# A change to a kernel

A Trainium2 kernel in Tile. Each change is traced through the code before it is run; then its result is given, and at the end why.

## The inputs

From the reference program:

~~~python
D_MODEL = 1024
BATCH = 1
SEQ = 256
DEPTH = 1
CHUNK = 64
GMLP_BLOCK = 128
GMLP_GROUPS = 4
GMLP_WIDTH = D_MODEL
GMLP_GROUP_DIM = GMLP_WIDTH // GMLP_GROUPS
SB_HEADS = 16
SB_HEAD_DIM = 64
SB_WIDTH = SB_HEADS * SB_HEAD_DIM
SB_QBLOCK = 128
D_FF = 2816
N_BRANCHES = 2
D_IN = 2 * GMLP_WIDTH + 3 * SB_WIDTH + N_BRANCHES * D_MODEL
EPS = 1e-6
DEPTH_2 = 2
N_HEADS = 16
HEAD_DIM = D_MODEL // N_HEADS
D_FF_2 = 4 * D_MODEL
N_A_LAYERS = DEPTH_2 // 2
N_B_LAYERS = DEPTH_2 - N_A_LAYERS
MOBA_BLOCK = 256
MOBA_TOPK = 3
MOBA_Q_CHUNK = 16
FOX_Q_BLOCK = 128
RMS_EPS = 1e-6
NEG_INF = -1e30
_drawn_inputs = setup_inputs
def setup_inputs(seed=0):
    out = dict(first_inputs(seed))
    for name, value in second_inputs(seed + 1).items():
        if name != "x":
            out[name + "_2"] = value
    return out
def setup_inputs(seed=0):
    import zlib
    import numpy as np
    out = dict(_drawn_inputs(seed))
    spreads = {}
    factors = {'b_gate': 5.164,
     'gmlp_ln_g': 4.17,
     'gmlp_ln_b': 3.738,
     'ff2_norm': 2.975,
     'attn_norm_2': 8.0,
     'kv_norm_2': 8.0,
     'mlp_norm_2': 3.553,
     'final_norm_2': 2.854}
    for name, (base, spread) in spreads.items():
        noise = np.random.default_rng([zlib.crc32(name.encode()), seed]).standard_normal(out[name].shape)
        drawn = base * np.exp(spread * noise) if base else spread * noise
        out[name] = __import__('jax').numpy.asarray(drawn.astype(out[name].dtype))
    for name, factor in factors.items():
        out[name] = (out[name] * factor).astype(out[name].dtype)
    return out
~~~

## The kernel

This version passes the check below. Parts that the changes do not touch are left out, as marked.

~~~python
from contextlib import ExitStack
import concourse.bass as bass
import concourse.tile as tile
from concourse import mybir
from concourse._compat import with_exitstack
F32 = mybir.dt.float32
F32R = mybir.dt.float32r
BF = mybir.dt.bfloat16
I32 = mybir.dt.int32
AF = mybir.ActivationFunctionType
OP = mybir.AluOpType
AX = mybir.AxisListType
D = 1024
T = 256
DFF = 2816
DFF2 = 4096
EPS = 1e-6
NEG = -1e30
RAW = 6
HI = 5
LO = 4
class Group:
    def __init__(self, ring, srcs, ktiles, xin, tok=False, stagger=0, wide=False):
        self.ring, self.srcs, self.ktiles, self.xin = ring, srcs, ktiles, xin
        self.tok, self.stagger, self.wide = tok, stagger, wide
        self.width = sum(c for _, _, c in srcs)
        self.banks = self.width // (128 if wide else 256)
        self.kph = 1024 // self.width
        self.ps = None
# ... lines 30 to 38 left out
):
    nc = tc.nc
    V, S, PE = nc.vector, nc.scalar, nc.tensor
    consts = ctx.enter_context(tc.tile_pool(name="consts", bufs=1))
    raws = ctx.enter_context(tc.tile_pool(name="raws", bufs=RAW))
    whis = ctx.enter_context(tc.tile_pool(name="whis", bufs=HI))
    wlos = ctx.enter_context(tc.tile_pool(name="wlos", bufs=LO))
    big = ctx.enter_context(tc.tile_pool(name="big", bufs=1))
    tmps = ctx.enter_context(tc.tile_pool(name="tmps", bufs=9))
    smalls = ctx.enter_context(tc.tile_pool(name="smalls", bufs=4))
    psum = ctx.enter_context(tc.tile_pool(name="psum", bufs=4, space=bass.MemoryType.PSUM))
    ctx.enter_context(tc.manual_schedule())
    def slot(i, shape, dt=F32, name="slot"):
        return big.tile(shape, dt, name=f"{name}{i}", tag=f"s{i}")
    def temp(dt=F32, name="tmp"):
        return tmps.tile([128, 768], dt, name=name, tag="tmp")
    def bank(ring):
        return psum.tile([128, 512], F32, name=f"ps{ring}", tag=f"ps{ring}")
    def flip(ring):
        return {"A": "B", "B": "A"}[ring]
    def both(ap):
        return ap.rearrange("p a t -> p (a t)")
    def raw32(ap):
        return ap.bitcast(F32)
    def v2(ap):
        return ap.rearrange("p (a b) -> p a b", a=2)
    def bc2(ap):
        return ap[:, None, :].to_broadcast([128, 2, T])
    halves, units, events, before, between = [], [], {}, {}, {}
    def at(u, fn, *a):
        events.setdefault(int(u), []).append((fn, a))
    def pre(u, fn, *a):
        before.setdefault(int(u), []).append((fn, a))
    def mid(u, fn, *a):
        between.setdefault(int(u), []).append((fn, a))
    def add(g):
        g.u0 = len(units)
        hs = []
        for k0 in range(0, g.ktiles, g.kph):
            hs.append(len(halves))
            halves.append((g, k0))
        n = len(hs) - g.stagger
        units.extend((g, [h]) for h in hs[:n])
        if g.stagger:
            units.append((g, hs[n:]))
        g.u1 = len(units) - 1
        return g
    raw_t, hi_t, lo_t = {}, {}, {}
    state = {"hi": 0, "lo": 0, "dma": 0}
    def issue_dma():
        h = state["dma"]
        if h >= len(halves):
            return
        state["dma"] += 1
        g, k0 = halves[h]
        t = raws.tile([128, g.kph, g.width], F32, name="raw", tag="raw")
        raw_t[h] = t
        off = 0
        for ap, c0, cols in g.srcs:
            ld = ap.shape[1]
            nc.sync.dma_start(
                t[:, :, off:off + cols],
                bass.AP(tensor=ap.tensor, offset=ap.offset + k0 * 128 * ld + c0,
                        ap=[[ld, 128], [128 * ld, g.kph], [1, cols]]))
            off += cols
    def split_hi(n):
        while state["hi"] <= min(n, len(halves) - 1):
            h = state["hi"]
            state["hi"] += 1
            hi_t[h] = whis.tile([128, 1024], F32R, name="whi", tag="whi")
            S.activation(hi_t[h], raw_t[h].rearrange("p k c -> p (k c)"), AF.Copy)
    def split_lo(n):
        while state["lo"] <= min(n, len(halves) - 1):
            h = state["lo"]
            state["lo"] += 1
            lo_t[h] = wlos.tile([128, 1024], F32R, name="wlo", tag="wlo")
            V.tensor_sub(lo_t[h], raw_t.pop(h).rearrange("p k c -> p (k c)"), raw32(hi_t[h]))
            issue_dma()
    def unit_mm(u):
        g, hs = units[u]
        if g.ps is None:
            g.ps = [bank(g.ring) for _ in range(g.banks)]
            g.started = [False] * g.banks
        seq = [(h, kl) for h in hs for kl in range(g.kph)]
        def mm(b, dst, lhsT, rhs, stop):
            PE.matmul(dst, lhsT, rhs, start=not g.started[b], stop=stop, skip_group_check=True)
            g.started[b] = True
        def ws(h, kl, b, parts=(0, 1, 2)):
            k = halves[h][1] + kl
            last = k == g.ktiles - 1
            if g.wide:
                col = kl * g.width + b * 128
                wh, wl = hi_t[h][:, col:col + 128], lo_t[h][:, col:col + 128]
                x = g.xin(k, b)
                if len(parts) == 3:
                    mm(b, g.ps[b][:, :T], wl, x[:, 0, :], False)
                    mm(b, g.ps[b], wh, both(x), last)
                for i in parts if len(parts) == 1 else ():
                    mm(b, g.ps[b][:, T:] if i == 1 else g.ps[b][:, :T], wl if i == 2 else wh,
                       x[:, int(i == 1), :], False)
                return
            for j in range(2):
                nt = 2 * b + j
                col = kl * g.width + nt * 128
                wh, wl = hi_t[h][:, col:col + 128], lo_t[h][:, col:col + 128]
                x = g.xin(k, nt)
                dst = g.ps[b][:, j * T:(j + 1) * T]
                for i in parts:
                    mm(b, dst, wl if i == 2 else wh, x[:, int(i == 1), :], last and j == 1 and i == 2)
        def tsm(h, kl, tok, chs):
            k = halves[h][1] + kl
            last = k == g.ktiles - 1
            nch = g.width // 512
            xh, xl = (g.xin(k, 0)[:, i, tok * 128:(tok + 1) * 128] for i in range(2))
            for ch in chs:
                col = kl * g.width + ch * 512
                b = tok * nch + ch
                mm(b, g.ps[b], xh, hi_t[h][:, col:col + 512], False)
                mm(b, g.ps[b], xh, lo_t[h][:, col:col + 512], False)
            for ch in chs:
                col = kl * g.width + ch * 512
                b = tok * nch + ch
                mm(b, g.ps[b], xl, hi_t[h][:, col:col + 512], last)
        if g.tok:
            nch = g.width // 512
            if len(hs) > 1:
                for b in range(g.banks):
                    for h, kl in seq:
                        tsm(h, kl, b // nch, (b % nch,))
            else:
                for h, kl in seq:
                    for tok in range(2):
                        tsm(h, kl, tok, range(nch))
        elif len(hs) > 1:
            for b in range(g.banks):
                for h, kl in seq:
                    ws(h, kl, b)
        elif u < 2:
            for b in range(g.banks):
                for i in range(3):
                    for h, kl in seq:
                        ws(h, kl, b, (i,))
        else:
            for h, kl in seq:
                for b in range(g.banks):
                    ws(h, kl, b)
    gains0 = tmps.tile([128, 768], F32, name="gains0", tag="tmp")
    V.memset(gains0[:, :128], 0.0)
    jp = consts.tile([128, 128], I32)
    nc.gpsimd.iota(jp, pattern=[[1, 128]], base=0, channel_multiplier=-1)
    ident = consts.tile([128, 128], F32)
    V.tensor_scalar(ident, jp, 0.0, None, op0=OP.is_equal)
    x_in = slot(0, [128, 2, D], name="xin")
    gains = consts.tile([128, 128], F32)
    V.memset(gains, 0.0)
    def rows(ap, r, n, dst=gains):
        nc.sync.dma_start(dst[r:r + n, :128], bass.AP(tensor=ap.tensor, offset=ap.offset, ap=[[128, n], [1, 128]]))
    def load_x(c0, cols):
        for t in range(2):
            nc.sync.dma_start(
                x_in[:, t, c0:c0 + cols],
                bass.AP(tensor=x.tensor, offset=x.offset + t * 128 * D + c0, ap=[[D, 128], [1, cols]]))
    load_x(0, 256)
    rows(ff1_norm, 0, 8, gains0)
    G_FF1, G_MIX, G_FF2, G_FIN, G_AT, G_KV, G_MLP, G_BG = 0, 8, 16, 24, 32, 48, 56, 72
    bs_bc = consts.tile([128, 4, 128], F32)
    w_s = consts.tile([128, 4, 128], F32)
    wf_raw = consts.tile([128, 8, 16], F32)
    bf_col = consts.tile([16, 1], F32)
    def load_consts():
        rows(mix_norm, G_MIX, 8)
        rows(ff2_norm, G_FF2, 8)
        rows(final_norm, G_FIN, 8)
        rows(attn_norm_2, G_AT, 16)
        rows(kv_norm_2, G_KV, 8)
        rows(mlp_norm_2, G_MLP, 16)
        rows(b_gate, G_BG, 16)
        for dst, ap, pat in (
                (w_s, gmlp_w_s, [[128, 128], [128 * 128, 4], [1, 128]]),
                (bs_bc, gmlp_b_s, [[0, 128], [128, 4], [1, 128]]),
                (wf_raw, w_f_2, [[16, 128], [128 * 16, 8], [1, 16]]),
                (bf_col, b_f_2, [[1, 16], [1, 1]])):
            nc.sync.dma_start(dst, bass.AP(tensor=ap.tensor, offset=ap.offset, ap=pat))
    gcol = consts.tile([128, 128], F32)
    gfa = consts.tile([128, 8], F32)
    ones = consts.tile([128, 128], F32)
    V.memset(ones, 1.0)
    eps = consts.tile([128, 1], F32)
    V.memset(eps, EPS)
    one = ones[:, 0:1]
    eps2 = consts.tile([128, 1], F32)
    V.memset(eps2, EPS * EPS)
    xT = consts.tile([128, 8, T], F32)
    identb = consts.tile([128, 128], BF)
    maskS = consts.tile([128, 2, 128], BF)
    maskF = consts.tile([128, 256], BF)
    tri = consts.tile([128, 128], F32R)
    nones = consts.tile([128, 128], F32R)
    dist = consts.tile([128, 384], F32)
    maskA = consts.tile([128, 384], F32)
    wmT = consts.tile([128, 4, 128], F32)
    def late_consts():
        V.tensor_copy(identb, ident)
        for j in range(2):
            V.tensor_scalar(maskS[:, j, :], jp, 0.0, NEG, op0=OP.is_le, op1=OP.mult)
            V.tensor_scalar(maskF[:, j * 128:(j + 1) * 128], jp, 0.0, NEG, op0=OP.is_gt, op1=OP.mult)
        V.tensor_scalar(tri, jp, 0.0, -1.0, op0=OP.is_le, op1=OP.mult)
        V.tensor_scalar(nones, ones, -1.0, None, op0=OP.mult)
        V.tensor_scalar(dist[:, 256:384], jp, -1.0, None, op0=OP.mult)
        V.tensor_copy(dist[:, 128:256], dist[:, 256:384])
        V.tensor_scalar(dist[:, 0:128], dist[:, 256:384], 128.0, None, op0=OP.add)
        V.memset(maskA[:, 0:128], 0.0)
        V.tensor_scalar(maskA[:, 128:256], jp, 0.0, NEG, op0=OP.is_gt, op1=OP.mult)
        V.tensor_scalar(maskA[:, 256:384], jp, 0.0, NEG, op0=OP.is_gt, op1=OP.mult)
    def w_s_prep(ring):
        p = bank(ring)
        for g in range(4):
            PE.transpose(p[:, g * 128:(g + 1) * 128], w_s[:, g, :], ident)
        V.tensor_copy(wmT, p.rearrange("p (g t) -> p g t", g=4))
        V.memset(wmT[64:128, :, 0:64], 0.0)
    def hn_tile():
        return [big.tile([128, 8, 2, T], F32R, name="hn", tag="hn")]
    def part(ts, k, i, n=1):
        per = 8 // len(ts) if len(ts) == 1 else 4
        v = ts[k // per][:, k % per:k % per + n, i, :]
        return v if n > 1 else v[:, 0, :]
    def xpair(ts, k):
        per = 8 // len(ts) if len(ts) == 1 else 4
        return ts[k // per][:, k % per]
    def split(hi, lo, src):
        S.activation(hi, src, AF.Copy)
        V.tensor_sub(lo, src, raw32(hi))
    def second(g, p, name="gs"):
        t = v2(temp(name=name)[:, :512])
        for j in range(2):
            S.activation(t[:, j, :], g.ps[2 * p + j][:, T:], AF.Copy)
        return t
    def first(g, p, t):
        for j in range(2):
            V.tensor_add(t[:, j, :], g.ps[2 * p + j][:, :T], t[:, j, :])
    def splits(n0, outs, i):
        for k in (n0, n0 + 1):
            for ts, cols in outs:
                if i == 0:
                    S.activation(part(ts, k, 0), xT[:, k, :], AF.Copy, scale=cols[:, k:k + 1])
                else:
                    V.scalar_tensor_tensor(part(ts, k, 1), xT[:, k, :], cols[:, k:k + 1], raw32(part(ts, k, 0)),
                                           op0=OP.mult, op1=OP.subtract)
    def resid(g, b, alpha, outs):
        xb = xT[:, 2 * b:2 * b + 2, :]
        V.scalar_tensor_tensor(xb, v2(g.ps[b]), alpha, xb, op0=OP.mult, op1=OP.add)
        splits(2 * b, outs, 0)
        splits(2 * b, outs, 1)
    def resid_wide(u, g, p, n0, alpha, outs):
        t = second(g, p, "rs")
        xb = xT[:, n0:n0 + 2, :]
        def add_on():
            V.scalar_tensor_tensor(xb, t, alpha, xb, op0=OP.mult, op1=OP.add)
            for j in range(2):
                V.scalar_tensor_tensor(xb[:, j, :], g.ps[2 * p + j][:, :T], alpha, xb[:, j, :],
                                       op0=OP.mult, op1=OP.add)
        pre(u + 1, add_on)
        mid(u + 1, splits, n0, outs, 0)
        pre(u + 2, splits, n0, outs, 1)
    R = {}
    def squares(half, cols=None):
        sq = []
        for b in (2 * half, 2 * half + 1):
            t = temp(name="sq")
            if cols is None:
                S.activation(v2(t[:, :512]), xT[:, 2 * b:2 * b + 2, :], AF.Square)
            else:
                for j in range(2):
                    k = 2 * b + j
                    S.activation(t[:, j * T:(j + 1) * T], xT[:, k, :], AF.Square, scale=cols[:, k:k + 1])
            sq.append(t[:, :512])
        return sq
    def norm_at(u, ring, two=False, cols=False, u0=None, fring=None):
        n = 512 if two else T
        gains_of = (None, gcol[:, G_FIN:G_FIN + 8]) if two else (None,)
        def a0():
            R.clear()
            R["acc"] = smalls.tile([128, 2, T], F32, name="acc", tag="acc", bufs=1)
            R["half"] = []
            for c in gains_of:
                sq = squares(0, c)
                V.tensor_add(sq[0], sq[0], sq[1])
                R["half"].append(sq[0])
        def a1():
            R["sq"] = [squares(1, c) for c in gains_of]
        def b():
            for i, (h, sq) in enumerate(zip(R["half"], R["sq"])):
                V.tensor_add(sq[0], sq[0], sq[1])
                V.tensor_add(h, h, sq[0])
                V.tensor_add(R["acc"][:, i, :], h[:, :T], h[:, T:])
        def c():
            p = bank(ring)
            R["p"] = p
            PE.matmul(p[:, :n], ones, both(R["acc"])[:, :n], start=True, stop=True)
            r = smalls.tile([128, T], F32, name="rstd", tag="rstd", bufs=2)
            S.activation(r, p[:, :T], AF.Sqrt, bias=eps, scale=1.0 / D)
            R["r"] = r
        def d():
            r = R["r"]
            V.reciprocal(r, r)
            if not two:
                e(r)
        def d2():
            r = smalls.tile([128, T], F32, name="rstd2", tag="rstd", bufs=2)
            S.activation(r, R["p"][:, :T], AF.Copy, scale=EPS)
            V.tensor_add(r, r, R["p"][:, T:2 * T])
            S.activation(r, r, AF.Sqrt, bias=eps2, scale=1.0 / D)
            V.reciprocal(r, r)
            e(r)
        def d3(ks):
            for k in ks:
                V.scalar_tensor_tensor(xT[:, k, :], xT[:, k, :], gcol[:, G_FIN + k:G_FIN + k + 1], R["r"],
                                       op0=OP.mult, op1=OP.mult)
        def e(r):
            R["bc"] = r
            if cols:
                rq = smalls.tile([128, T], F32, name="rq", tag="rq", bufs=1)
                V.tensor_scalar(rq, r, 0.125, None, op0=OP.mult)
                R["q"] = rq
        def f():
            r = R["bc"]
            p = bank(fring or ring)
            for t in range(2):
                PE.transpose(p[:, t * 128:(t + 1) * 128], r[:, t * 128:(t + 1) * 128], ident)
            rc = smalls.tile([128, 2], F32, name="rcol", tag="rcol", bufs=2)
            V.tensor_copy(rc, p[:, :T].rearrange("p (t c) -> p t c", t=2)[:, :, 0])
            R["col"] = rc
        pre(u + 1 if u0 is None else u0, a0)
        pre(u + 2, a1)
        mid(u + 2, b)
        v = u + 4 if two else u + 3
        at(v, c)
        if two:
            pre(v + 1, d2)
            pre(v + 4, d)
            for i in range(4):
                pre(v + 5 + i, d3, (2 * i, 2 * i + 1))
        else:
            pre(v + 1, d)
        if cols:
            at(v + 3, f)
    def colsof(base, i=0):
        return gcol[:, base + 8 * i:base + 8 * i + 8]
    A, B = "A", "B"
    cur = {}
    def hn_in(k, nt):
        return xpair(cur["hn"], k)
    def fixed_in(name):
        def f(k, nt):
            ts = cur[name]
            assert (id(ts), k) in ready, (name, k)
            return xpair(ts, k)
        return f
    ready = set()
    def hidden(name, slots):
        def mk():
            cur[name] = [slot(i, [128, 4, 2, T], F32R, name=name) for i in slots]
        return mk
    def put_hidden(u, name, nt, src):
        ts = cur[name]
        def lo():
            V.tensor_sub(part(ts, nt, 1, 2), src, raw32(part(ts, nt, 0, 2)))
            ready.update((id(ts), nt + j) for j in range(2))
        S.activation(part(ts, nt, 0, 2), src, AF.Copy)
        pre(u + 1, lo)
    def ffn(ring, name, wg, wu, wd, slots):
        r, lead = ring, None
        for i in range(DFF // 256):
            g = add(Group(r, [(wg, 256 * i, 256), (wu, 256 * i, 256)], 8, hn_in, wide=True))
            if lead is None:
                lead = g
                at(g.u0, hidden(name, slots))
                norm_at(g.u0, flip(r), u0=None if g.u0 else 2)
            def gate2(g=g):
                g.gate = second(g, 0, "gt")
            def gate1(g=g):
                first(g, 0, g.gate)
                V.tensor_mul(g.gate, g.gate, bc2(R["bc"]))
            def gate0(g=g):
                S.activation(g.gate, g.gate, AF.Silu)
                g.up = second(g, 1, "ut")
            def up1(g=g):
                first(g, 1, g.up)
                V.tensor_mul(g.up, g.up, bc2(R["bc"]))
                V.tensor_mul(g.up, g.up, g.gate)
            def up0(g=g, i=i):
                put_hidden(g.ev + 2, name, 2 * i, g.up)
            g.ev = max(g.u1, lead.u0 + 4)
            at(g.ev, gate2)
            pre(g.ev + 1, gate1)
            mid(g.ev + 1, gate0)
            pre(g.ev + 2, up1)
            mid(g.ev + 2, up0)
            r = flip(r)
        return down(r, wd, DFF // 128, fixed_in(name))
    def down(r, w, ktiles, xin, stagger=2):
        return [add(Group((r, flip(r))[i], [(w, 512 * i, 512)], ktiles, xin, stagger=i * stagger, wide=True))
                for i in range(2)]
    g1, u1, d1 = ff1_w_gate[0], ff1_w_up[0], ff1_w_down[0]
    ff1 = ffn(A, "ffa", g1, u1, d1, (1, 2, 3, 4, 5, 6))
    def resid_to(gs, alpha, bases, second=(8, 2)):
        outs = []
        def mk():
            cur["hn"] = hn_tile()
            outs.append((cur["hn"], bases[0]()))
        def mk2():
            if len(bases) > 1:
                cur["hn2"] = [slot(i, [128, 4, 2, T], F32R, name="kv") for i in second]
                outs.append((cur["hn2"], bases[1]()))
        at(gs[0].u1, mk)
        at(gs[0].u1, mk2)
        for i in range(4):
            if len(gs) > 1:
                g, p = gs[i // 2], i % 2
                u = g.u1 + p * (1 if g.stagger else 2)
                at(u, lambda u=u, g=g, p=p, i=i: resid_wide(u, g, p, 2 * i, alpha, outs))
            else:
                at(gs[0].u1 + i // 2, lambda i=i: resid(gs[0], i, alpha, outs))
    resid_to(ff1, 0.5, [lambda: colsof(G_MIX)])
    win = w_in[0]
    r = flip(ff1[1].ring)
    gates = []
    for i in range(4):
        gates.append(add(Group(r, [(win, 5120 + i * 512, 512)], 8, hn_in, wide=True)))
        r = flip(r)
    norm_at(gates[0].u0, flip(gates[0].ring), cols=True, fring=gates[0].ring)
    at(gates[0].u0 + 1, late_consts)
    at(gates[0].u0 + 1, w_s_prep, flip(gates[0].ring))
    lnp = {}
    def ln_load():
        lnp["t"] = slot(2, [128, 2, D], name="lnp")
        for i, ap in enumerate((gmlp_ln_g, gmlp_ln_b)):
            S.dma_start(lnp["t"][:, i, :], bass.AP(tensor=ap.tensor, offset=ap.offset, ap=[[0, 128], [1, D]]))
    at(gates[0].u0 + 3, ln_load)
    def gate_evac(u, g, q, p):
        i, nt = q // 2, 4 * (q % 2) + 2 * p
        if nt == 0:
            cur["gate", i] = slot((0, 7)[i], [128, 8, T], name="gate")
        t = second(g, p, "gl")
        def g1():
            first(g, p, t)
            V.tensor_mul(t, t, bc2(R["bc"]))
        def g0():
            for j in range(2):
                S.activation(cur["gate", i][:, nt + j, :], t[:, j, :], AF.Sigmoid,
                             bias=gcol[:, G_BG + 8 * i + nt + j:G_BG + 8 * i + nt + j + 1])
        pre(u + 1, g1)
        mid(u + 1, g0)
    for q, g in enumerate(gates):
        for p in range(2):
            u = max(g.u1, gates[0].u0 + 4) + p
            at(u, gate_evac, u, g, q, p)
    gv = add(Group(r, [(win, D, D)], 8, hn_in, tok=True))
    gu = []
    for i in range(2):
        r = flip(r)
        gu.append(add(Group(r, [(win, 512 * i, 512)], 8, hn_in, wide=True)))
    def gv_evac(b):
        if b == 0:
            cur["gv"] = slot(8, [128, 2, D], name="gv")
        t, ch = divmod(b, 2)
        S.activation(cur["gv"][:, t, ch * 512:(ch + 1) * 512], gv.ps[b], AF.Gelu, scale=R["col"][:, t:t + 1])
    def gu_evac(u, b):
        if b == 0:
            cur["u"] = slot(1, [128, 8, T], name="u")
        t = second(gu[b // 2], b % 2, "ul")
        def g1():
            first(gu[b // 2], b % 2, t)
            V.tensor_mul(t, t, bc2(R["bc"]))
        pre(u + 1, g1)
        mid(u + 1, S.activation, cur["u"][:, 2 * b:2 * b + 2, :], t, AF.Gelu)
    def ln_stats():
        mv = smalls.tile([128, 8, 2], F32, name="mv", tag="mv", bufs=1)
        for i in range(8):
            t, g = divmod(i, 4)
            st = smalls.tile([128, 6], F32, name="st", tag="st", bufs=4)
            V.bn_stats(st, cur["gv"][:, t, g * 256:(g + 1) * 256])
            V.bn_aggr(mv[:, i, :], st)
        rs = smalls.tile([128, 8], F32, name="lnr", tag="lnr", bufs=1)
        S.activation(rs, mv[:, :, 1], AF.Sqrt, bias=eps, scale=1.0)
        V.reciprocal(rs, rs)
        lnp["mv"], lnp["rs"] = mv, rs
    def ln_apply(hf, t):
        for g in (2 * hf, 2 * hf + 1):
            i = 4 * t + g
            xg = cur["gv"][:, t, g * 256:(g + 1) * 256]
            V.tensor_scalar(xg, xg, lnp["mv"][:, i, 0:1], lnp["rs"][:, i:i + 1],
                            op0=OP.subtract, op1=OP.mult)
        c = slice(hf * 512, (hf + 1) * 512)
        xt = cur["gv"][:, t, c]
        V.tensor_mul(xt, xt, lnp["t"][:, 0, c])
        V.tensor_add(xt, xt, lnp["t"][:, 1, c])
    SP = r
    def spatial_pe(b):
        p = cur["sp", b] = bank(SP)
        for j in range(2):
            ct = 2 * b + j
            for n in range(2):
                PE.matmul(p[:, (2 * j + n) * 128:(2 * j + n + 1) * 128],
                          cur["gv"][:, n, ct * 128:(ct + 1) * 128], wmT[:, b, :], start=True, stop=True)
    def spatial_evac(u, b):
        if b == 0:
            cur["ya"] = [slot(i, [128, 4, 2, T], F32R, name="ya") for i in (3, 4)]
        t = temp(name="sm")
        V.tensor_add(t[:, :512].rearrange("p (a b) -> p a b", a=4),
                     cur["sp", b].rearrange("p (a b) -> p a b", a=4),
                     bs_bc[:, b, None, :].to_broadcast([128, 4, 128]))
        V.tensor_mul(v2(t[:, :512]), v2(t[:, :512]), cur["u"][:, 2 * b:2 * b + 2, :])
        yh, yl = (part(cur["ya"], 2 * b, i, 2) for i in range(2))
        S.activation(yh, v2(t[:, :512]), AF.Copy)
        mid(u, V.tensor_sub, yl, v2(t[:, :512]), raw32(yh))
# ... lines 555 to 572 left out
        def b():
            for i in range(2):
                V.tensor_sub(qk[:, 2 * i + 1], ts[i], raw32(qk[:, 2 * i]))
            cur["qk", gi] = qk
        pre(u + 1, b)
    def v_evac(g, ch, s):
        if ch == 0:
            cur["v"] = slot(s, [128, 2, D], name="v")
        for t in range(2):
            S.activation(cur["v"][:, t, ch * 512:(ch + 1) * 512], g.ps[t], AF.Copy, scale=R["col"][:, t:t + 1])
    def qkv_groups(ring, wq, q0, wk, k0, wv, v0, kin, slots, vslot, wait=0):
        def xin(k, nt):
            return hn_in(k, nt) if nt < 2 else kin(k, nt)
        qs = []
        def qk(gi):
            g = add(Group(ring, [(wq, q0 + 256 * gi, 256), (wk, k0 + 256 * gi, 256)], 8, xin))
            g.ev = max(g.u1, qs[0].u0 + wait + gi if qs else g.u0 + wait)
            at(g.ev, qk_evac, g.ev, g, gi, slots)
            qs.append(g)
        def vg(ch):
            g = add(Group(ring, [(wv, v0 + 512 * ch, 512)], 8, kin, tok=True))
            at(g.u1, v_evac, g, ch, vslot)
            vs.append(g)
        vs = []
        qk(0)
        qk(1)
        vg(0)
        qk(2)
        vg(1)
        qk(3)
        return qs, vs
    def pair_units(qs, vs, step, lag, first=1):
        us = []
        for p in range(8):
            u = max(qs[p // 2].ev + 1, vs[p // 4].u1 + 1 - lag, qs[0].u0 + first)
            if us:
                u = max(u, us[-1] + step)
            us.append(u)
        return us
    def qk_of(p):
        qk = cur["qk", p // 2]
        return [qk[:, i, p % 2, :] for i in range(4)]
    def pv(u, p, w, O, name):
# ... lines 616 to 625 left out
        S.activation(part(ts, p, 0), O[:, 0:256], AF.Copy)
        def lo():
            V.tensor_sub(part(ts, p, 1), O[:, 0:256], raw32(part(ts, p, 0)))
            ready.add((id(ts), p))
        pre(u + 1, lo)
    def scores(banks, c, n, left, right, cl, cr, start):
        for i, j in ((0, 0), (0, 1), (1, 0)):
            for h in range(2):
                rw = slice(64 * h, 64 * h + 64)
                PE.matmul(banks[h][:, c:c + n], left[i][rw, cl:cl + 128], right[j][rw, cr:cr + n],
                          start=start and i + j == 0, stop=i == 1, skip_group_check=True)
    sb = {}
    def stick_1(ring, p):
        qh, ql, kh, kl = qk_of(p)
        hb = [bank(ring), bank(ring)]
        sb[p] = hb
        scores(hb, 0, 256, (kh, kl), (qh, ql), 0, 0, True)
        scores(hb, 256, 128, (kh, kl), (qh, ql), 128, 128, False)
        a = temp(name="za")
        for h in range(2):
            PE.matmul(v2(hb[h])[:, :, 0:128], identb, maskS, start=False, stop=True, skip_group_check=True)
            V.tensor_scalar(a[:, h * 384:h * 384 + 384], hb[h][:, :384], 30.0, None, op0=OP.min)
        sb[p, "a"] = a
    def stick_2(p):
        a = sb[p, "a"]
        S.activation(a, a, AF.Exp)
        S.activation(a, a, AF.Ln, bias=one)
    def stick_2b(p):
        hb = sb[p]
        a = sb[p, "a"]
        for h in range(2):
            ah = a[:, h * 384:h * 384 + 384]
            V.tensor_max(ah, hb[h][:, :384], ah)
        h, l = temp(F32R, name="sph"), temp(F32R, name="spl")
        S.activation(h, a, AF.Copy)
        sb[p, "s"] = (h, l)
    def stick_2c(p):
        h, l = sb[p, "s"]
        V.tensor_sub(l, sb[p, "a"], raw32(h))
    def stick_3(p):
        hb = sb[p]
        w = temp(name="sw")
        for h in range(2):
            o = h * 384
            for i, s in enumerate(sb[p, "s"]):
                PE.matmul(hb[h][:, :384], tri, s[:, o:o + 384], start=False, stop=False, skip_group_check=True)
            for i, s in enumerate(sb[p, "s"]):
                PE.matmul(hb[h][:, 128:256], nones, s[:, o + 256:o + 384], start=False, stop=i == 1,
                          skip_group_check=True)
            S.activation(w[:, o:o + 384], hb[h][:, :384], AF.Exp)
        sb[p, "w"] = w
    def stick_4(u, p):
        pv(u, p, sb[p, "w"], sb[p][0], "yb")
    QR = flip(SP)
# ... lines 680 to 693 left out
    def brA_evac(g, i, b):
        n0 = 4 * i + 2 * b
        ga = cur["gate", 0][:, n0:n0 + 2, :]
        V.tensor_mul(ga, ga, v2(g.ps[b]))
    for i, g in enumerate(brA):
        for b in range(2):
            at(g.u1, brA_evac, g, i, b)
    def brB_evac(banks):
        if banks[0] == 0:
            cur["mg"] = [slot(i, [128, 4, 2, T], F32R, name="mg") for i in (3, 4)]
        ts = []
        mg = cur["mg"]
        def lo(i):
            b = banks[i]
            V.tensor_sub(part(mg, 2 * b, 1, 2), ts[i], raw32(part(mg, 2 * b, 0, 2)))
            ready.update((id(mg), 2 * b + j) for j in range(2))
# ... lines 710 to 722 left out
    ff2 = ffn(flip(wout[1].ring), "ffb", ff2_w_gate[0], ff2_w_up[0], ff2_w_down[0], (5, 6, 7, 8, 0, 1))
    resid_to(ff2, 0.5, [lambda: gfa])
    def soft_1(ring, p, terms, ct=None):
        qh, ql, kh, kl = qk_of(p)
# ... lines 727 to 731 left out
        mx = smalls.tile([128, 2, 2], F32, name="mx", tag="mx", bufs=3)
# ... lines 733 to 746 left out
    def soft_2(p):
        s, mx = sb[p, "s"]
        sm = smalls.tile([128, 4], F32, name="sm", tag="smx", bufs=3)
        V.memset(sm, 0.0)
        cols = ((0, 256), (256, 384), (384, 640), (640, 768))
        for i, (a, b) in enumerate(cols):
            S.activation(s[:, a:b], s[:, a:b], AF.Exp, bias=mx[:, i:i + 1], accum_out=sm[:, i:i + 1])
        sb[p, "m"] = sm
    def soft_2b(p):
        s, sm = sb[p, "s"][0], sb[p, "m"]
        V.reciprocal(sm, sm)
        for i, (a, b) in enumerate(((0, 256), (256, 384), (384, 640), (640, 768))):
            V.tensor_scalar(s[:, a:b], s[:, a:b], sm[:, i:i + 1], None, op0=OP.mult)
# ... lines 760 to 771 left out
    def soft_4(u, p, name):
        pv(u, p, sb[p, "w"], sb[p][0], name)
    slopes = [2.0 ** (-8.0 * (i + 1) / 16) for i in range(16)]
    def moba_bias(h):
        if h % 5 == 0 and h < 15:
            cur["bias", h // 5] = slot(2 + h // 5, [128, 5, 384], name="bias")
        if h < 15:
            bt = cur["bias", h // 5][:, h % 5, :]
        else:
            bt = cur["bias", 3] = consts.tile([128, 384], F32, name="bias15")
        V.scalar_tensor_tensor(bt, dist, -slopes[h], maskA, op0=OP.mult, op1=OP.add)
    def moba_terms(h):
        bt = cur["bias", h // 5][:, h % 5, :] if h < 15 else cur["bias", 3]
        return bt[:, :256], bt[:, 256:]
    def fox_terms(h):
        ncb = cur["ncb"][h // 8][:, h % 8, :]
        return ncb, ncb[:, :128]
    def soft_attention(qs, vs, ring, name, terms, first, ct=None):
        for p, u in enumerate(pair_units(qs, vs, 2, 2, first)):
            at(u, soft_1, ring, p, terms, ct)
            at(u, soft_2, p)
            (at if any(g.ev == u + 1 for g in qs) else mid)(u + 1, soft_2b, p)
            at(u + 2, soft_3, p)
            at(u + 3, soft_4, u + 3, p, name)
    def mlp(ring, name, w, slots):
        r, lead = ring, None
        for i in range(8):
            g = add(Group(r, [(w, 512 * i, 512)], 8, hn_in, wide=True))
            if i == 0:
                at(g.u0, hidden(name, slots))
                norm_at(g.u0, flip(r))
            def evac(u, g, i, p):
                t = second(g, p, "rl")
                def e1():
                    first(g, p, t)
                    V.scalar_tensor_tensor(t, t, 0.0, bc2(R["bc"]), op0=OP.max, op1=OP.mult)
                def e0():
                    S.activation(t, t, AF.Square)
                    put_hidden(u + 1, name, 4 * i + 2 * p, t)
                pre(u + 1, e1)
                mid(u + 1, e0)
            lead = g if i == 0 else lead
            for p in range(2):
                u = max(g.u1, lead.u0 + 4) + p
                at(u, evac, u, g, i, p)
            r = flip(r)
        return r
    for h in range(16):
        at(ff2[0].u0 - 43 + h, moba_bias, h)
    wqkv = moba_w_qkv_2[0]
    r = flip(ff2[1].ring)
    qs, vs = qkv_groups(r, wqkv, 0, wqkv, D, wqkv, 2 * D, hn_in, (1, 7), 0, wait=7)
    norm_at(qs[0].u0, flip(r), two=True, cols=True)
    at(qs[0].u1, hidden("oa", (8, 5)))
    wo = add(Group(r, [(w_o_2[0], 0, D)], 8, fixed_in("oa"), stagger=2))
    soft_attention(qs, vs, flip(r), "oa", moba_terms, 8)
    resid_to([wo], 1.0, [lambda: colsof(G_MLP)])
    r = mlp(flip(r), "ma", w_up_2[0], (2, 3, 4, 0, 1, 6, 7, 5))
    dn = down(r, w_down_2[0], 32, fixed_in("ma"))
    resid_to(dn, 1.0, [lambda: colsof(G_AT, 1), lambda: colsof(G_KV)])
    def kv_in(k, nt):
        return xpair(cur["hn2"], k)
    FR = flip(dn[1].ring)
    FP = flip(FR)
    qs, vs = qkv_groups(FR, fox_w_q_2[0], 0, w_kv_2, 0, w_kv_2, D, kv_in, (0, 1), 6, wait=5)
    norm_at(qs[0].u0, FP, cols=True)
    fx = {}
    def fox_f0():
        fx["wf"] = wf = slot(7, [128, 2, 8, 128], F32R, name="wf")
        nc.gpsimd.memset(raw32(wf), 0.0)
        split(wf[:, 0, :, 0:16], wf[:, 1, :, 0:16], wf_raw)
        fx["sel"] = sel = slot(3, [128, 16, 128], F32R, name="sel")
        V.tensor_copy(sel, ident[:, 0:16, None].to_broadcast([128, 16, 128]))
    def fox_f1():
        wf = fx["wf"]
        p = bank(FP)
        for k in range(8):
            h, l = (kv_in(k, 0)[:, i, :] for i in range(2))
            PE.matmul(p[:, :T], wf[:, 0, k, :], h, start=k == 0, stop=False, skip_group_check=True)
            PE.matmul(p[:, :T], wf[:, 0, k, :], l, start=False, stop=False, skip_group_check=True)
            PE.matmul(p[:, :T], wf[:, 1, k, :], h, start=False, stop=k == 7, skip_group_check=True)
        fx["p"] = p
    def fox_f2():
        fv, av = temp(name="f")[:16, :T], temp(name="fa")[:16, :T]
        V.tensor_mul(fv, fx["p"][:16, :T], R["bc"][:16, :])
        V.tensor_scalar(fv, fv, bf_col[:, 0:1], None, op0=OP.add)
        V.tensor_scalar(av, fv, -30.0, None, op0=OP.max)
        S.activation(av, av, AF.Exp, scale=-1.0)
        S.activation(av, av, AF.Ln, bias=one[:16])
        fx["f"] = fv, av
        fx["cpad"] = cpad = temp(name="cpad")
        nc.gpsimd.memset(cpad[:, :512], 0.0)
    def fox_f3():
        fv, av = fx["f"]
        cpad = fx["cpad"]
        V.scalar_tensor_tensor(fv, av, -1.0, fv, op0=OP.mult, op1=OP.min)
        V.tensor_tensor_scan(cpad[:16, :T], one[:16].to_broadcast([16, T]), fv, 0.0, OP.mult, OP.add)
        V.tensor_scalar(cpad[:16, T:512], cpad[:16, :T], -1.0, None, op0=OP.mult)
        ch, cl = temp(F32R, name="cph"), temp(F32R, name="cpl")
        split(ch[:, :T], cl[:, :T], cpad[:, T:512])
        fx["cc"] = (fx["sel"], ch, cl)
    def fox_f3b():
        cpad = fx["cpad"]
        p = bank(FP)
        for t in range(2):
            PE.transpose(p[:, t * 128:(t + 1) * 128], cpad[:, t * 128:(t + 1) * 128], ident)
        ct = smalls.tile([128, 2, 16], F32, name="ct", tag="ct", bufs=1)
        for t in range(2):
            V.tensor_copy(ct[:, 1 - t, :], p[:, t * 128:t * 128 + 16])
        cur["ct"] = ct
        cur["ncb"] = [slot(4, [128, 8, T], name="ncb"), slot(5, [128, 8, T], name="ncb")]
    def fox_f4(j):
        sel, ch, cl = fx["cc"]
        for b in range(2 * j, 2 * j + 2):
            p = bank(FP)
            for i in range(2):
                h = 2 * b + i
                for c, s in enumerate((ch, cl)):
                    PE.matmul(p[:, i * T:(i + 1) * T], sel[:, h, :], s[:, :T], start=c == 0, stop=c == 1,
                              skip_group_check=True)
            dst = cur["ncb"][b // 4][:, 2 * b % 8:2 * b % 8 + 2, :]
            S.activation(dst, v2(p), AF.Copy)
# ... lines 894 to 907 left out
    last = add(Group(r, [(w_down_2[1], 0, D)], 32, fixed_in("mb"), tok=True, stagger=4))
    fin = {}
    def x_back():
        fin["x"] = slot(2, [128, 2, D], name="xtok")
        gs = big.tile([128, 2, D], F32, name="fings", tag="hn")
# ... lines 913 to 922 left out
    def finish():
        sss, rs, ys = [], [], {}
        for t in range(2):
            sss.append(smalls.tile([128, 3], F32, name="ss", tag="ss", bufs=2))
            rs.append(smalls.tile([128, 1], F32, name="fr", tag="fr", bufs=2))
            V.memset(sss[t], 0.0)
        def add(t, hf, n=1):
            w = 512 // n
            for i in range(n):
                c = hf * 512 + i * w
                xh = fin["x"][:, t, c:c + w]
                V.tensor_add(xh, xh, last.ps[2 * t + hf][:, i * w:(i + 1) * w])
                S.activation(fin["sq"][:, c:c + w], xh, AF.Square, accum_out=sss[t][:, hf + i:hf + i + 1])
        def gain(t, hf):
            y = ys[t, hf] = temp(name="yo")[:, :512]
            V.tensor_mul(y, fin["x"][:, t, hf * 512:(hf + 1) * 512], fin["g"][:, hf * 512:(hf + 1) * 512])
        def norm(t):
            V.reduce_sum(rs[t], sss[t], axis=AX.X)
            S.activation(rs[t], rs[t], AF.Sqrt, bias=eps, scale=1.0 / D)
        def store(t):
            V.reciprocal(rs[t], rs[t])
            V.tensor_scalar(ys[t, 0], ys[t, 0], rs[t], None, op0=OP.mult)
            if t:
                S.activation(ys[t, 1], ys[t, 1], AF.Copy, scale=rs[t])
            else:
                V.tensor_scalar(ys[t, 1], ys[t, 1], rs[t], None, op0=OP.mult)
            for hf in range(2):
                (S if t and hf else nc.sync).dma_start(
                    bass.AP(tensor=out.tensor, offset=out.offset + t * 128 * D + hf * 512,
                            ap=[[D, 128], [1, 512]]), ys[t, hf])
        add(0, 0)
        gain(0, 0)
        add(0, 1)
        gain(0, 1)
        norm(0)
        store(0)
        add(1, 0)
        gain(1, 0)
        add(1, 1, 2)
        gain(1, 1)
        norm(1)
        store(1)
    at(last.u1 - 3, S.preload_act_table, AF.Sqrt)
    at(last.u1, finish)
    issue_dma()
    load_x(256, 256)
    issue_dma()
    load_x(512, 512)
    for _ in range(RAW - 2):
        issue_dma()
    S.preload_act_table(AF.Copy)
    p = bank(A)
    warm = bank(A)
    def warm_up(n):
        for _ in range(n):
            PE.transpose(warm[:, :128], ident, ident)
    cur["hn"] = hn_tile()
    xps = {}
    def first_half():
        g = halves[0][0]
        state["hi"] = state["lo"] = 1
        wh, wl = whis.tile([128, 1024], F32R, name="whi", tag="whi"), wlos.tile([128, 1024], F32R, name="wlo", tag="wlo")
        hi_t[0], lo_t[0] = wh, wl
        wh, wl = (t.rearrange("p (k c) -> p k c", c=g.width) for t in (wh, wl))
        w = raw_t.pop(0)
        parts = [slice(i * 128, i * 128 + 128) for i in range(g.banks)]
        return ([lambda c=c: S.activation(wh[:, :, c], w[:, :, c], AF.Copy) for c in parts],
                [lambda c=c: V.tensor_sub(wl[:, :, c], w[:, :, c], raw32(wh[:, :, c])) for c in parts])
    def x_turn(b):
        xps[b] = bank(B)
        for t in range(2):
            for j in range(2):
                k = 2 * b + j
                PE.transpose(xps[b][:, j * T + t * 128:j * T + (t + 1) * 128],
                             x_in[:, t, k * 128:(k + 1) * 128], ident)
    def x_bank(b, whi=(), wlo=()):
        if b not in xps:
            x_turn(b)
        p = xps[b]
        for j in range(2):
            S.activation(part(cur["hn"], 2 * b + j, 0), p[:, j * T:(j + 1) * T], AF.Copy,
                         scale=gcol[:, 2 * b + j:2 * b + j + 1])
        for fn in whi:
            fn()
        for j in range(2):
            k = 2 * b + j
            V.scalar_tensor_tensor(part(cur["hn"], k, 1), p[:, j * T:(j + 1) * T], gcol[:, k:k + 1],
                                   raw32(part(cur["hn"], k, 0)), op0=OP.mult, op1=OP.subtract)
        for fn in wlo:
            fn()
    warm_up(10)
    x_turn(0)
    PE.transpose(p[:, :128], gains0[:, :128], ident)
    V.tensor_copy(gcol[:, 0:8], p[:, 0:8])
    warm_up(6)
    x_bank(0, *first_half())
    issue_dma()
    x_bank(1)
    warm_up(6)
    def x_keep():
        for b in range(4):
            if b % 2:
                V.tensor_copy(xT[:, 2 * b:2 * b + 2, :], v2(xps[b]))
            else:
                S.activation(xT[:, 2 * b:2 * b + 2, :], v2(xps[b]), AF.Copy)
    for i, fn in ((1, x_keep), (1, lambda: x_bank(3)), (0, lambda: x_bank(2))):
        events.setdefault(i, []).insert(0, (fn, ()))
    def all_gains():
        p = bank(A)
        PE.transpose(p[:, :128], gains, ident)
        V.tensor_copy(gcol[:, 8:128], p[:, 8:128])
        V.tensor_mul(gfa, gcol[:, G_FIN:G_FIN + 8], gcol[:, G_AT:G_AT + 8])
    at(2, load_consts)
    at(7, all_gains)
    for u in range(len(units)):
        for fn, a in before.get(u, []):
            fn(*a)
        split_hi(units[u][1][-1] + HI - 2)
        split_lo(units[u][1][-1] + LO - 2)
        for fn, a in between.get(u, []):
            fn(*a)
        unit_mm(u)
        for fn, a in events.get(u, []):
            fn(*a)
    for u in sorted(events):
        assert u < len(units), u
_INS = [
    "x", "ff1_norm", "ff1_w_gate", "ff1_w_up", "ff1_w_down", "mix_norm", "w_in", "b_gate", "gmlp_ln_g",
    "gmlp_ln_b", "gmlp_w_s", "gmlp_b_s", "w_branch_a", "w_branch_b", "w_out", "ff2_norm", "ff2_w_gate",
    "ff2_w_up", "ff2_w_down", "final_norm", "attn_norm_2", "moba_w_qkv_2", "fox_w_q_2", "w_o_2",
    "kv_norm_2", "w_kv_2", "w_f_2", "b_f_2", "mlp_norm_2", "w_up_2", "w_down_2", "final_norm_2",
]
_OUTS = [((1, 256, 1024), "float32")]
def kernel(**inputs):
# ... lines 1057 to 1063 left out
    for name in _INS:
        a = _np.ascontiguousarray(inputs[name])
        arrays[f"in_{name}_dram"] = a
        args.append(nc.dram_tensor(f"in_{name}_dram", a.shape, _mybir.dt.from_np(a.dtype), kind="ExternalInput").ap())
    for i, (shape, dtype) in enumerate(_OUTS):
        dt = _mybir.dt.from_np(_np.dtype(dtype))
        args.append(nc.dram_tensor(f"out_{i}_dram", shape, dt, kind="ExternalOutput").ap())
# ... lines 1071 to 1076 left out
~~~

## The check

Each version is built for the chip and then run in the instruction-level simulator with its race detector on. The run must end, and the outputs must be finite and agree with the reference within bounds. A version can fail by a data race, a semaphore race, a deadlock, NaN or inf, wrong values, a read of memory that it has not written, or a refusal by the build. The simulator fills memory that was never written with NaN and refuses most reads of bytes that still belong to an earlier tile. Tile gives a tile its slot at its first write; tiles of one tag take their slots in the order in which the code first writes them, while other ready work may be reordered; a deadlock over slots is found when the kernel is built.

## Change 1, to the kernel above

~~~diff
--- before.py
+++ after.py
@@ -130,9 +130,10 @@
                 col = kl * g.width + b * 128
                 wh, wl = hi_t[h][:, col:col + 128], lo_t[h][:, col:col + 128]
                 x = g.xin(k, b)
-                if len(parts) == 3:
-                    mm(b, g.ps[b][:, :T], wl, x[:, 0, :], False)
-                    mm(b, g.ps[b], wh, both(x), last)
+                if parts == "hi":
+                    mm(b, g.ps[b], wh, both(x), False)
+                elif parts == "lo":
+                    mm(b, g.ps[b][:, :T], wl, x[:, 0, :], last)
                 for i in parts if len(parts) == 1 else ():
                     mm(b, g.ps[b][:, T:] if i == 1 else g.ps[b][:, :T], wl if i == 2 else wh,
                        x[:, int(i == 1), :], False)
@@ -171,17 +172,19 @@
                         tsm(h, kl, tok, range(nch))
         elif len(hs) > 1:
             for b in range(g.banks):
-                for h, kl in seq:
-                    ws(h, kl, b)
+                for i in ("hi", "lo") if g.wide else ((0, 1, 2),):
+                    for h, kl in seq:
+                        ws(h, kl, b, i)
         elif u < 2:
             for b in range(g.banks):
                 for i in range(3):
                     for h, kl in seq:
                         ws(h, kl, b, (i,))
         else:
-            for h, kl in seq:
-                for b in range(g.banks):
-                    ws(h, kl, b)
+            for i in ("hi", "lo") if g.wide else ((0, 1, 2),):
+                for h, kl in seq:
+                    for b in range(g.banks):
+                        ws(h, kl, b, i)
     gains0 = tmps.tile([128, 768], F32, name="gains0", tag="tmp")
     V.memset(gains0[:, :128], 0.0)
     jp = consts.tile([128, 128], I32)
@@ -191,15 +194,14 @@
     x_in = slot(0, [128, 2, D], name="xin")
     gains = consts.tile([128, 128], F32)
     V.memset(gains, 0.0)
-    def rows(ap, r, n, dst=gains):
-        nc.sync.dma_start(dst[r:r + n, :128], bass.AP(tensor=ap.tensor, offset=ap.offset, ap=[[128, n], [1, 128]]))
-    def load_x(c0, cols):
-        for t in range(2):
-            nc.sync.dma_start(
-                x_in[:, t, c0:c0 + cols],
-                bass.AP(tensor=x.tensor, offset=x.offset + t * 128 * D + c0, ap=[[D, 128], [1, cols]]))
-    load_x(0, 256)
-    rows(ff1_norm, 0, 8, gains0)
+    def rows(ap, r, n, dst=gains, eng=nc.sync):
+        eng.dma_start(dst[r:r + n, :128], bass.AP(tensor=ap.tensor, offset=ap.offset, ap=[[128, n], [1, 128]]))
+    def load_x(eng, b):
+        eng.dma_start(
+            x_in[:, :, b * 256:(b + 1) * 256],
+            bass.AP(tensor=x.tensor, offset=x.offset + b * 256, ap=[[D, 128], [128 * D, 2], [1, 256]]))
+    rows(ff1_norm, 0, 8, gains0, S)
+    load_x(nc.sync, 0)
     G_FF1, G_MIX, G_FF2, G_FIN, G_AT, G_KV, G_MLP, G_BG = 0, 8, 16, 24, 32, 48, 56, 72
     bs_bc = consts.tile([128, 4, 128], F32)
     w_s = consts.tile([128, 4, 128], F32)
@@ -237,19 +239,22 @@
     dist = consts.tile([128, 384], F32)
     maskA = consts.tile([128, 384], F32)
     wmT = consts.tile([128, 4, 128], F32)
-    def late_consts():
-        V.tensor_copy(identb, ident)
-        for j in range(2):
-            V.tensor_scalar(maskS[:, j, :], jp, 0.0, NEG, op0=OP.is_le, op1=OP.mult)
-            V.tensor_scalar(maskF[:, j * 128:(j + 1) * 128], jp, 0.0, NEG, op0=OP.is_gt, op1=OP.mult)
-        V.tensor_scalar(tri, jp, 0.0, -1.0, op0=OP.is_le, op1=OP.mult)
-        V.tensor_scalar(nones, ones, -1.0, None, op0=OP.mult)
-        V.tensor_scalar(dist[:, 256:384], jp, -1.0, None, op0=OP.mult)
-        V.tensor_copy(dist[:, 128:256], dist[:, 256:384])
-        V.tensor_scalar(dist[:, 0:128], dist[:, 256:384], 128.0, None, op0=OP.add)
-        V.memset(maskA[:, 0:128], 0.0)
-        V.tensor_scalar(maskA[:, 128:256], jp, 0.0, NEG, op0=OP.is_gt, op1=OP.mult)
-        V.tensor_scalar(maskA[:, 256:384], jp, 0.0, NEG, op0=OP.is_gt, op1=OP.mult)
+    def late_consts(i):
+        if i == 0:
+            V.tensor_copy(identb, ident)
+            for j in range(2):
+                V.tensor_scalar(maskS[:, j, :], jp, 0.0, NEG, op0=OP.is_le, op1=OP.mult)
+                V.tensor_scalar(maskF[:, j * 128:(j + 1) * 128], jp, 0.0, NEG, op0=OP.is_gt, op1=OP.mult)
+        elif i == 1:
+            V.tensor_scalar(tri, jp, 0.0, -1.0, op0=OP.is_le, op1=OP.mult)
+            V.tensor_scalar(nones, ones, -1.0, None, op0=OP.mult)
+            V.tensor_scalar(dist[:, 256:384], jp, -1.0, None, op0=OP.mult)
+            V.tensor_copy(dist[:, 128:256], dist[:, 256:384])
+        else:
+            V.tensor_scalar(dist[:, 0:128], dist[:, 256:384], 128.0, None, op0=OP.add)
+            V.memset(maskA[:, 0:128], 0.0)
+            V.tensor_scalar(maskA[:, 128:256], jp, 0.0, NEG, op0=OP.is_gt, op1=OP.mult)
+            V.tensor_scalar(maskA[:, 256:384], jp, 0.0, NEG, op0=OP.is_gt, op1=OP.mult)
     def w_s_prep(ring):
         p = bank(ring)
         for g in range(4):
@@ -319,18 +324,16 @@
         def a0():
             R.clear()
             R["acc"] = smalls.tile([128, 2, T], F32, name="acc", tag="acc", bufs=1)
-            R["half"] = []
-            for c in gains_of:
-                sq = squares(0, c)
-                V.tensor_add(sq[0], sq[0], sq[1])
-                R["half"].append(sq[0])
+            R["half"] = [squares(0, c) for c in gains_of]
         def a1():
             R["sq"] = [squares(1, c) for c in gains_of]
-        def b():
-            for i, (h, sq) in enumerate(zip(R["half"], R["sq"])):
+            for sq in R["half"]:
                 V.tensor_add(sq[0], sq[0], sq[1])
-                V.tensor_add(h, h, sq[0])
-                V.tensor_add(R["acc"][:, i, :], h[:, :T], h[:, T:])
+        def b(i):
+            h, sq = R["half"][i][0], R["sq"][i]
+            V.tensor_add(sq[0], sq[0], sq[1])
+            V.tensor_add(h, h, sq[0])
+            V.tensor_add(R["acc"][:, i, :], h[:, :T], h[:, T:])
         def c():
             p = bank(ring)
             R["p"] = p
@@ -370,8 +373,10 @@
             R["col"] = rc
         pre(u + 1 if u0 is None else u0, a0)
         pre(u + 2, a1)
-        mid(u + 2, b)
-        v = u + 4 if two else u + 3
+        mid(u + 2, b, 0)
+        if two:
+            mid(u + 3, b, 1)
+        v = u + 4 if two or u0 is not None else u + 3
         at(v, c)
         if two:
             pre(v + 1, d2)
@@ -428,7 +433,7 @@
                 V.tensor_mul(g.up, g.up, g.gate)
             def up0(g=g, i=i):
                 put_hidden(g.ev + 2, name, 2 * i, g.up)
-            g.ev = max(g.u1, lead.u0 + 4)
+            g.ev = max(g.u1, lead.u0 + 4 + (lead.u0 == 0))
             at(g.ev, gate2)
             pre(g.ev + 1, gate1)
             mid(g.ev + 1, gate0)
@@ -439,6 +444,9 @@
     def down(r, w, ktiles, xin, stagger=2):
         return [add(Group((r, flip(r))[i], [(w, 512 * i, 512)], ktiles, xin, stagger=i * stagger, wide=True))
                 for i in range(2)]
+    at(11, w_s_prep, A)
+    for i in range(3):
+        at(13 + 2 * i, late_consts, i)
     g1, u1, d1 = ff1_w_gate[0], ff1_w_up[0], ff1_w_down[0]
     ff1 = ffn(A, "ffa", g1, u1, d1, (1, 2, 3, 4, 5, 6))
     def resid_to(gs, alpha, bases, second=(8, 2)):
@@ -467,8 +475,6 @@
         gates.append(add(Group(r, [(win, 5120 + i * 512, 512)], 8, hn_in, wide=True)))
         r = flip(r)
     norm_at(gates[0].u0, flip(gates[0].ring), cols=True, fring=gates[0].ring)
-    at(gates[0].u0 + 1, late_consts)
-    at(gates[0].u0 + 1, w_s_prep, flip(gates[0].ring))
     lnp = {}
     def ln_load():
         lnp["t"] = slot(2, [128, 2, D], name="lnp")
@@ -817,7 +823,7 @@
             r = flip(r)
         return r
     for h in range(16):
-        at(ff2[0].u0 - 43 + h, moba_bias, h)
+        at(ff2[0].u0 + 2 + h, moba_bias, h)
     wqkv = moba_w_qkv_2[0]
     r = flip(ff2[1].ring)
     qs, vs = qkv_groups(r, wqkv, 0, wqkv, D, wqkv, 2 * D, hn_in, (1, 7), 0, wait=7)
@@ -965,12 +971,14 @@
     at(last.u1 - 3, S.preload_act_table, AF.Sqrt)
     at(last.u1, finish)
     issue_dma()
-    load_x(256, 256)
+    load_x(S, 1)
+    S.preload_act_table(AF.Sqrt)
     issue_dma()
-    load_x(512, 512)
-    for _ in range(RAW - 2):
+    load_x(S, 2)
+    issue_dma()
+    load_x(S, 3)
+    for _ in range(RAW - 3):
         issue_dma()
-    S.preload_act_table(AF.Copy)
     p = bank(A)
     warm = bank(A)
     def warm_up(n):
~~~

### Trace

1. The hunks in diff order.
- `ws`: the wide branch now takes `"hi"` or `"lo"`; it touches wide PSUM banks and start/stop flags.
- `unit_mm`: passes over `("hi","lo")` when wide, else `((0,1,2),)`.
- `rows`, `load_x`: engine argument; one DMA per 256 columns; `x_in` (tag s0), `gains0`.
- `late_consts(i)`: three portions of the masks, `tri`, `nones`, `dist`, `maskA`.
- `norm_at`: adds moved from `a0` to `a1`; `b(i)`; `v = u + 4` also when `u0` is given; tags tmp, acc, and the bank of `ring`.
- `ffn`: `g.ev` lower bound is 5 for the first lead.
- New `at(11, w_s_prep, A)`, and `late_consts` at 13, 15, 17; the old two calls go.
- `moba_bias` moves to `ff2[0].u0 + 2 + h`; tags s2, s3, s4.
- Start-up: `load_x(S, 1..3)`, the table preload, `issue_dma` counts.

2. Does `ws` still add the same products? With `"hi"`, `len(parts)` is 2, so the single-part loop runs over `()`. Each k gives wh·[xh|xl] over 512 columns, then `"lo"` adds wl·xh to columns 0:256. At the first k of a wide bank, `start=True` now writes the entire bank; every later write accumulates. Units 0 and 1 pass `(i,)` of length 1: part 0 starts columns 0:256 and clears the bank's bits, and part 1 then overwrites 256:512 on clear bits, as the Trainium skill's PSUM page describes for `first_mm`. Units 2 and 3 of group 0 find `started` true. Sums agree.

3. `stop` now falls only on columns 0:256. Does a half-bank stop matter? The non-wide path stops only when `j == 1 and i == 2`, and the matmul carries `skip_group_check=True`; the PSUM page says `last_mm` has no observable effect. Non-wide groups get the one tuple `(0,1,2)`, so their order is unchanged.

4. `load_x(eng, b)`: the destination is [128, 2, 256], the source `[[D,128],[128*D,2],[1,256]]` at offset 256b. For b = 3 the last column is 1023, the last row 255: in bounds. b = 0..3 fill all of `x_in` before `x_turn` reads. `gains0` columns 0:128 are memset by V, then 8 rows are written by a DMA on S, then transposed; Tile sees all three accesses. S issues DMAs elsewhere too (`ln_load`), and HWDGE covers ACT.

5. DMA counts at start-up: 1 + 1 + 1 + (RAW − 3) = 6 raws, equal to `RAW` and to the old 1 + 1 + 4. Closed.

6. `late_consts`: i = 1 writes `dist[:, 256:384]` at unit 15, i = 2 reads it at 17. `jp`, `ones`, `ident` exist from the start. Their readers (`stick_1`, `stick_3`, `soft_1`, `moba_bias`) come dozens of units later: ff1 alone has 44 gate/up units.

7. `moba_bias`: `ff2[0]` has 22 k-tiles, kph 2, so 11 units; `ff2[1]` has 9 + 1. Calls h = 0..15 fall on u0+2 to u0+17, inside those 21. s2, s3, s4 held, among others, `lnp` and `mg`, whose printed uses precede ff2; `ffb` uses 5, 6, 7, 8, 0, 1. The first `soft_1` is at least 8 units into qkv. Bias is written in time.

8. `norm_at` with `two=True`: `a0` writes four `sq` temporaries, `a1` four more: eight of nine tmp slots. The last `rs` of `resid_wide` is freed by `add_on` in `before[u+1]`, ahead of `a1` at u+2. `b(0)` at u+2 and `b(1)` at u+3 both precede `c` at u+4. This fits.

9. `norm_at` with `u0=2`: only the first `ffn`, with u = 0, ring `flip("A")` = B. `a0`, `a1`, `b(0)` are at unit 2. `c` was at 3 and is now at 4. Which psB slots are free at event 4? The pool has 4 buffers per tag. A gate/up group has width 512 and is wide, so `banks` = 512 // 128 = 4; kph = 2, so 8 k-tiles make 4 units. Group 0 is ring A, units 0–3; group 1 is ring B, units 4–7; group 2 is ring A, units 8–11.

10. Order of the main loop: `unit_mm(u)` runs, then `events[u]`. `unit_mm(4)` takes four `bank("B")` and, through `for b in range(g.banks)`, writes each of them. Then event 4 runs `c`: `p = bank(ring)` and `PE.matmul(p[:, :n], ones, ...)`. That is a fifth live psB tile. Formerly, at event 3, the four B banks held only the `xps` tiles, last read by `x_keep` at event 1, and `c`'s tile was read before unit 4.

11. What frees a psB slot for `c`? Group 1's banks must complete their sums and be read. The remaining matmuls are in units 5, 6, 7, later on PE than `c`'s matmul. So `c`'s matmul waits for a release that needs later matmuls of the same PE queue; the PSUM page states that matmuls start and complete in program order. In written order this is a cycle on PE alone.

12. Can reordering break the cycle? Ready work may move ahead in general, and group 1's matmuls do not depend on `c`. Group 1's `gate2` and the add in `gate1` do not need `R["bc"]` either, so a free scheduler could drain group 1 first. But the body runs under `tc.manual_schedule()`, and event placement elsewhere respects written order: `all_gains` at 7 takes psA just after `up1` in `before[7]` reads group 0's last banks and just before group 2 takes four at unit 8. The old `w_s_prep` at `gates[0].u0 + 1` similarly followed the last `add_on`. The name and this placement point to kept order, though the Trainium skill does not say.

13. `at(11, w_s_prep, A)`: group 2 took all four psA banks at unit 8. At event 11, `w_s_prep` is listed ahead of `gate2`, because its `at` call precedes `ffn`. Its transposes need a bank whose readers are `gate2` (S) and `gate1` (V, `before[12]`). `V.tensor_copy(wmT, ...)` waits for the transposes and stands ahead of `gate1`'s add on V. In written order this is a second cycle: PE waits on V, V waits on PE. A free psA window opens only after `up1` in `before[13]`.

14. `g.ev`: group 0 evacuates at 5, `d` is in `before[5]`, and `gate1` at 6 finds `R["bc"]` in Python. Group 0's last read in `before[7]` still precedes unit 8. The shift itself is consistent with rstd coming a unit later.

15. Forecast: arithmetic, bounds and SBUF tags hold. The earliest fault is the fifth live psB tile requested at event 4, followed by the fifth psA tile at event 11; in the order written each waits on a release that lies behind it. A slot deadlock at build is expected. The remaining doubt is whether the scheduler lifts later ready work over the blocked instructions.

Verdict before the run: it deadlocks (chance of passing: 20 in 100).

### Result

The version deadlocked.

~~~text
DeadlockException: Deadlock detected!
Tile psB_393 (needed by I-394, InstMatmult from kernel.py::340) is waiting for a slot of tag 'psB' (without tag= or offset=, a tile's tag is its name) of pool 'psum' (bufs=4); all of that tag's slots are held by psB_373, psB_374, psB_375, psB_376.
Tile raw_402 (needed by I-403, InstDMACopy from kernel.py::99) is waiting for a slot of tag 'raw' (without tag= or offset=, a tile's tag is its name) of pool 'raws' (bufs=6); all of that tag's slots are held by raw_201, raw_206, raw_256, raw_310, raw_347, raw_370.
If the tiles on a line above must be live at the same time, raise bufs= for their tag or give some of them another tag.
  line 1079, in kernel: with _tile.TileContext(nc) as tc:
~~~

## Trying a fix

Steps 9 to 11 found it: psB_393, for I-394, is the tile of `c` at event 4, and psB_373 to psB_376 are group 1's four banks. raw_402 is a consequence. Step 13 found the same slip in `at(11, w_s_prep, A)`, so both need a free bank.

~~~diff
--- before.py
+++ after.py
@@ -378,5 +378,5 @@
             mid(u + 3, b, 1)
         v = u + 4 if two or u0 is not None else u + 3
-        at(v, c)
+        (at if u0 is None else mid)(v, c)
         if two:
             pre(v + 1, d2)
@@ -445,5 +445,5 @@
         return [add(Group((r, flip(r))[i], [(w, 512 * i, 512)], ktiles, xin, stagger=i * stagger, wide=True))
                 for i in range(2)]
-    at(11, w_s_prep, A)
+    at(11, w_s_prep, B)
     for i in range(3):
         at(13 + 2 * i, late_consts, i)
~~~

Between 4 puts `c` and its Sqrt read ahead of unit 4's four banks, after `x_keep` has read the start-up banks; `d` stays in before 5. Ring B's group 1 is last read in before 9 and group 3 starts at unit 12, so event 11 finds room. No buffer is added. Eight `sq` temporaries fit nine slots. The remaining risk is a fault in the reordered start-up loads or wide sums, hidden so far by the failed build. Chance of passing: 88 in 100.

The patched version passed the check.

The run confirms that `c` in between 4 and `w_s_prep` on ring B build and pass together; neither hunk ran alone, and the patched version was not run on a chip. It cures the fault for the check, without another buffer. It gives up part of the change: `c` stands before unit 4's matmuls again, while `d` stays in before 5. By the same count of banks, event 3 would also do for `c`, and event 14 on ring A for `w_s_prep`; the latter was not run.

## Why change 1 failed

The rule comes from the code's bank counts and the message's slot list: under the manual schedule, when all the slots of a tag are held, the first write of a further tile deadlocks if every release of a slot needs work that is written behind it on its own engine, or behind an instruction that waits for it on another. Before the change event 3 protected `c`, after the `xps` reads at event 1 and before unit 4. `w_s_prep` was protected by its old place at `gates[0].u0 + 1`.

On a chip. The build stops while the instructions are being ordered, so no program exists and nothing reaches a chip.

The trace in hindsight. Steps 9 to 11 decided it: four B banks written by unit 4, a fifth asked for at event 4, readers from event 7 on. The result agrees with step 12's guess about `manual_schedule`: nothing behind `c` was lifted ahead to free a bank.

Step 13 is false in "A free psA window opens only after `up1` in `before[13]`". `gate1` in `before[12]` makes the last read of group 2's first two banks, so two psA slots are free from there. Its cycle at event 11 still follows, since all four banks are held when `w_s_prep` asks. No run shows it; the patched version lacks it, because ring B is free between `before[9]` and unit 12.

Step 7's account of `mg` rests partly on left-out lines.

To carry over. When a step that first writes a tile moves under a manual schedule, list the tiles of its tag that are live at the new place, and check that a slot is free there or is freed by a last use written earlier.
